# A change to a kernel

A Trainium2 kernel in raw Bass. Each change is traced through the code before it is run; then its result is given, and at the end why.

## The inputs

From the reference program:

~~~python
D_MODEL = 1024
BATCH = 1
SEQ = 256
DEPTH = 2
N_MIXERS = 2
N_RWKV_LAYERS = (DEPTH + 1) // 2
N_DSA_LAYERS = DEPTH // 2
N_META = 16
D_FF = 2816
NORM_EPS = 1e-6
HEAD_DIM = 64
ROPE_DIM = HEAD_DIM // 4
ROPE_THETA = 500000.0
RWKV_HEADS = D_MODEL // HEAD_DIM
D_DECAY_LORA = 64
D_AAA_LORA = 64
D_GATE_LORA = 160
RWKV_LN_EPS = 64e-5
ATT_HEADS = D_MODEL // HEAD_DIM
ATT_KV_HEADS = 4
ATT_GROUP = ATT_HEADS // ATT_KV_HEADS
IDX_HEADS = 8
IDX_DIM = 64
TOPK_MAX = 256
Q_BLOCK = 128
ATT_Q_W = ATT_HEADS * HEAD_DIM
ATT_KV_W = ATT_KV_HEADS * HEAD_DIM
IDX_Q_W = IDX_HEADS * IDX_DIM
ATT_SPLITS = (ATT_Q_W, ATT_Q_W + ATT_KV_W, ATT_Q_W + 2 * ATT_KV_W,
              ATT_Q_W + 2 * ATT_KV_W + IDX_Q_W, ATT_Q_W + 2 * ATT_KV_W + IDX_Q_W + IDX_DIM)
ATT_IN_W = ATT_Q_W + 2 * ATT_KV_W + IDX_Q_W + IDX_DIM + IDX_HEADS
DEPTH_2 = 1
RET_HEADS = 4
RET_DV = D_MODEL // RET_HEADS
RET_DK = RET_DV // 2
RET_CHUNK = 128
SC_WIDTH = D_MODEL
CONV_WIDTH = 3
NSA_DH = 64
WINDOW = 512
def setup_inputs(seed=0):
    out = dict(first_inputs(seed))
    for name, value in second_inputs(seed + 1).items():
        if name != "x":
            out[name + "_2"] = value
    return out
def setup_inputs(seed=0):
    import zlib
    import numpy as np
    out = dict(_drawn_inputs(seed))
    spreads = {}
    factors = {'rk_w1': 2.879,
     'rk_w2': 3.019,
     'rk_k_k': 2.696,
     'at_q_g': 8.0,
     'at_k_g': 8.0,
     'attn_norm_w_2': 3.171,
     'ret_norm_w_2': 39.097,
     'nsa_cmp_pos_2': 200.0,
     'ffn_norm_w_2': 15.925,
     'final_norm_w_2': 20.354,
     'nsa_cmp_w1_2': 3.472,
     'nsa_cmp_w2_2': 3.124}
    for name, (base, spread) in spreads.items():
        noise = np.random.default_rng([zlib.crc32(name.encode()), seed]).standard_normal(out[name].shape)
        drawn = base * np.exp(spread * noise) if base else spread * noise
        out[name] = __import__('jax').numpy.asarray(drawn.astype(out[name].dtype))
    for name, factor in factors.items():
        out[name] = (out[name] * factor).astype(out[name].dtype)
    return out
~~~

## The kernel

This version passes the check below. Parts that the changes do not touch are left out, as marked.

~~~python
from contextlib import ExitStack
import numpy as np
import concourse.bass as bass
from concourse import mybir
ALU = mybir.AluOpType
ACT = mybir.ActivationFunctionType
F32 = mybir.dt.float32
F32R = mybir.dt.float32r
AX_X = mybir.AxisListType.X
P = 128
D = 1024
DT = D // P
SEQ = 256
N_META = 16
T = SEQ + N_META
CHUNKS = [(0, N_META), (N_META, P), (N_META + P, P)]
HD = 64
# ... lines 18 to 21 left out
PER = 16
HALF = PER // 2
SPLIT_RING = 4
# ... lines 25 to 44 left out
def stage_starts():
    starts, at = [], 0
    for s, (name, kt, nt) in enumerate(STAGES):
# ... lines 48 to 56 left out
def half_at(pos):
    return 2 * (pos // PER - len([n for n in WHOLE_SLOTS if n < pos // PER])) + pos % PER // HALF
PARAMS = {}
def _param(name, columns):
    PARAMS[name] = (sum(c for _, c in PARAMS.values()), columns)
for _n, _c in (("norm", 48), ("mix", 48), ("w0", 8), ("a0", 8), ("k_k", 8), ("k_a", 8), ("r_k", 8),
               ("lnx_g", 8), ("lnx_b", 8), ("q_g", 1), ("k_g", 1), ("norm2", 8), ("ret_norm", 8),
               ("sc_conv", 24), ("cmp_pos", 32), ("ffn_norm2", 8), ("ffn_conv", 132), ("final", 8)):
    _param(_n, _c)
N_PARAM = sum(c for _, c in PARAMS.values())
# ... lines 67 to 73 stand in the diff
    _const(_n, *_s)
N_CONST = sum(int(np.prod(s)) for _, s in CONSTS.values())
EPS_RMS, EPS_LNX, EPS_RET = range(3)
def constants():
    c = {n: np.zeros((P,) + s, np.float32) for n, (_, s) in CONSTS.items()}
    r = np.arange(P)
# ... lines 80 to 85 stand in the diff
                c[name][base + d + half, base + d] = -1
                c[name][base + d, base + half + d] = 1
    for n in range(LEVELS):
        m = 1 << n
# ... lines 90 to 94 left out
    c["reset"][:] = 1
    for t0, _ in CHUNKS:
        c["reset"][:, t0] = 0
    inv = (np.float32(500000.0) ** (-np.arange(0, 16, 2, dtype=np.float32) / 16)).astype(np.float32)
    ang = (np.arange(T, dtype=np.float32)[:, None] * inv).astype(np.float32)
# ... lines 100 to 103 left out
    ang = (np.arange(SEQ, dtype=np.float32)[:, None] * theta).astype(np.float32)
    c["ret_cos"][:] = np.cos(ang).T[r % 64]
    c["ret_sin"][:] = np.sin(ang).T[r % 64]
    for n, (t0, size) in enumerate(CHUNKS):
# ... lines 108 to 120 left out
    return np.stack(out, axis=1).astype(np.float32).reshape(P, -1)
def build(nc, stream, x_in, params, consts, decay, out):
    with ExitStack() as ctx:
# ... lines 124 to 127 left out
        S = Semaphores()
# ... lines 129 to 137 left out
        rms = at_next("rms", [P, 2, T])
# ... lines 139 to 143 left out
        group = at_next("group", [P, 9664])
# ... lines 145 to 147 left out
        H = at_next("H", [P, DT, T])
        out_parts = place[0]
        T0 = at_next("T0", [P, DT, T])
        T1 = at_next("T1", [P, DT, T])
        T2 = at_next("T2", [P, DT, T])
        A = at_next("A", [P, 48, T])
# ... lines 154 to 164 left out
        ps = ctx.enter_context(nc.psum_tensor("ps", [P, 8, 512], F32))
        def const(name):
            at, shape = CONSTS[name]
            v = con[:, at:at + int(np.prod(shape))]
            return v.rearrange("p (a b) -> p a b", a=shape[0]) if len(shape) == 2 else v
        def param(name, n=0):
            at = PARAMS[name][0] + 8 * n
            return par[:, at:at + 8]
# ... lines 173 to 175 left out
        def eps(n):
            at = CONSTS["eps"][0] + n
            return con[:, at:at + 1]
        def carve(owner, *shapes):
            at, views = 0, []
            for shape in shapes:
                n = int(np.prod(shape))
                v = owner[:, at:at + n]
                if len(shape) == 2:
                    v = v.rearrange("p (a b) -> p a b", a=shape[0])
                if len(shape) == 3:
                    v = v.rearrange("p (a b c) -> p a b c", a=shape[0], b=shape[1])
                if len(shape) == 4:
                    v = v.rearrange("p (a b c d) -> p a b c d", a=shape[0], b=shape[1], c=shape[2])
                views.append(v)
                at += n
            assert at <= owner.shape[1], at
            return views
        ident, ones, head_ones = const("ident"), const("ones"), const("head_ones")
        rope_swap, ret_swap, level, tri = const("rope_swap"), const("ret_swap"), const("level"), const("tri")
        RK_ORDER = (1, 2, 0)
        RK_LEVELS = [C.bit_length() - 1 for _, C in CHUNKS]
        rk_ar, rk_bkv, rk_s, rk_sc, *rest = carve(
            group, (2, 2, T), (3, 2, T), (2, 2, HD), (2, 2), *[(6, P)] * 3, *[(4, 2, C) for _, C in CHUNKS] * 2)
        rk_tm, rk_lb, rk_lk = rest[0:3], rest[3:6], rest[6:9]
        rest = carve(T1[:, :, :].rearrange("p a t -> p (a t)"), *[(4, C) for _, C in CHUNKS] * 2)
        rk_x, rk_xt = rest[0:3], rest[3:6]
        *rk_ym, rk_z, rk_sa = carve(T2[:, :, :].rearrange("p a t -> p (a t)"), *[(4, C) for _, C in CHUNKS],
# ... lines 204 to 209 stand in the diff
        (ns_gate, ns_cmp_hid, ns_cmp_k, ns_cmp_v, ns_kc, ns_vc, ds_wi, ds_top) = carve(
            small, (2, 48), (2, 4 * N_CMP), (4 * N_CMP,), (4, HD), (N_CMP,), (HD,), (2, 8), (8,))
        ret_vt = A[:, 24:32, :].rearrange("p a t -> p (a t)")[:, 0:2048].rearrange("p (c j v) -> p c j v", c=2, j=8)
        ret_st = A[:, 32:40, :].rearrange("p a t -> p (a t)")[:, 0:2048].rearrange("p (h c q) -> p h c q", h=4, c=2)
        ret_decay = T1[:, :, :].rearrange("p a t -> p (a t)")[:, 0:2048]
        DSA_STEPS = [(c, c, t0, C, 0, at_kg[:, 0, 0:t0 + C], T1[:, c, 0:t0 + C],
                      [(k0, KC, at_vg[0:KC, kc, :]) for kc, (k0, KC) in enumerate(CHUNKS[:c + 1])], True, True)
                     for c, (t0, C) in enumerate(CHUNKS)]
        NSA_STEPS = []
        for c in range(2):
            t0, keys = N_META + c * P, (c + 1) * P
            NSA_STEPS.append((3 * c, c, t0, P, 0, ns_kc[:, :], const("neg_cmp")[:, c, :],
                              [(0, N_CMP, ns_vc[0:N_CMP, :])], True, False))
            for b in range(2):
                NSA_STEPS.append((3 * c + 1 + b, c, t0, P, 1 + b, at_kg[:, b, N_META:N_META + keys],
                                  const("neg")[:, 1 + c, N_META:N_META + keys],
# ... lines 226 to 228 left out
        def rk_level_bank(c, i):
            C = CHUNKS[c][1]
            bank, at = ((6 + i // 2, i % 2 * 256), (i, 0), (3 + i, 0))[c]
            return ps[0:C, bank, at:at + 4 * C].rearrange("p (q t) -> p q t", q=4)
        EMPTIED_BY = {"rk_o": "dve", "at_o": "dve", "mix_out": "dve", "ffn_out": "dve", "cmp_v2": "act"}
        tiles_before, act_before, dve_before, owners = [], [], [], []
# ... lines 235 to 251 left out
        FFN_NORMS = (0, 2, 3, 5, 7)
# ... lines 253 to 257 left out
        def tiles_done(name, nth=0):
            s = stage_number(name, nth)
            return tiles_before[s] + STAGES[s][2]
        @block.sync
        def _(sp):
# ... lines 263 to 294 left out
            sp.dma_start(out.rearrange("p (a t) -> p a t", a=DT), H[:, :, TB]).then_inc(S["out_stored"], 16)
            sp.wait_ge(S["out_stored"], 16)
        @block.tensor
        def _(pe):
# ... lines 299 to 308 left out
            def out_tile(bank, pos, rhs, kt, turn=None, size=T, before_k=None):
                for k in range(kt):
# ... lines 311 to 314 left out
                    if k == kt - 1:
                        mm.then_inc(S["linear_ready"], 1)
# ... lines 317 to 326 left out
            def split_out_tile(bank, pos, kt, high, low, turn=None, size=T, before_k=None):
# ... lines 328 to 350 left out
                mm.then_inc(S["linear_ready"], 1)
# ... lines 352 to 413 left out
            def norm_sum(n, k, size):
                pe.wait_ge(S["squares_ready"], DT * n + k + 1)
                mm = pe.matmul(ps[:, 4, 0:size], ones, normed[:, k, T - size:T], start=(k == 0), stop=(k == DT - 1))
                if k == DT - 1:
                    mm.then_inc(S["square_sum_ready"], 1)
            def norm_sums(n, size=T, first=DT - 2):
                for k in range(first, DT):
                    norm_sum(n, k, size)
            def per_tile(weights, source, banks, size, done):
# ... lines 423 to 428 stand in the diff
            rk_heads = [(2 * par + u, par, u, HD * par) for par in range(2) for u in range(2)]
            def rk_products(g, j, c):
                t0, C = CHUNKS[c]
                now = slice(t0, t0 + C)
# ... lines 433 to 435 left out
                for i in range(3):
                    for u in range(2):
                        n = 2 * i + u
                        mm = pe.transpose(ps[0:C, n // 4, n % 4 * P:(n % 4 + 1) * P], rk_bkv[:, i, u, now], ident)
                mm.then_inc(S["rk_turned"], 1)
                for i, bank in ((0, (2, 6)[j % 2]), (1, 4)):
# ... lines 442 to 444 left out
                    for q, par, u, p in rk_heads:
                        o = ps[0:C, bank + par, u * 256:(u + 1) * 256].rearrange("p (a t) -> p a t", a=2)[:, :, 0:C]
# ... lines 447 to 509 left out
            def attend(g, pre, steps, o_bank):
                count, chunks = len(steps), steps[-1][1] + 1
                def logits(n, c, t0, C, _, keys, *rest):
                    if n == 0:
                        pe.wait_ge(S[pre + "_staged"], g + 1)
                    else:
                        pe.wait_ge(S[pre + "_biased"], g * count + n)
# ... lines 517 to 522 left out
                def values(n, c, t0, C, _, keys, bias, parts, first, last):
                    pe.wait_ge(S[pre + "_probs"], g * count + (n + 1))
# ... lines 525 to 530 left out
                    pe.wait_ge(S[pre + "_probs_copied"], g * count + (n + 1))
# ... lines 532 to 541 left out
                for i in range(count + 1):
                    if i < count:
                        logits(*steps[i])
                    if i:
                        values(*steps[i - 1])
            pe.sem_inc(S["act_emptied"], 2)
            pe.sem_inc(S["dve_emptied"], 2)
            pe.wait_ge(S["consts_loaded"], 32)
            full = slice(0, T)
            norm_sums(0, first=0)
            feed_forward(0)
            norm_sums(1)
            for i, (name, high, low) in enumerate((("rk_r", in_high, in_low), ("rk_k", out_high, out_low),
# ... lines 555 to 558 left out
            linear("rk_w1", lambda k: T0[:, k, :])
            pe.wait_ge(S["act_emptied"], owners[tiles_done("rk_w1") - 1][1])
            linear("rk_w2", lambda k: rk_lora[:, 0, :])
            pe.wait_ge(S["rk_mixed"], 28)
# ... lines 563 to 577 stand in the diff
                for j, c in enumerate(RK_ORDER):
                    rk_products(g, j, c)
                pe.wait_ge(S["rk_masked"], g * 6 + 6)
                pe.wait_ge(S["rk_tm_copied"], g * 3 + 3)
# ... lines 582 to 587 left out
                        rk_merge(g, c, n)
                for c in range(3):
                    rk_state(g, c)
            pe.wait_ge(S["rk_y_copied"], 13)
# ... lines 592 to 598 stand in the diff
            norm_sums(3)
            feed_forward(2)
            norm_sums(4)
            normed_linear("at_in", 4)
            pe.wait_ge(S["ds_squared"], 1)
            per_tile(head_ones, lambda i: A[:, 20 + i, :], range(8), T, "ds_summed")
            pe.wait_ge(S["ds_rooted"], 1)
            per_tile(head_ones, lambda i: A[:, 28 + i, :], range(4), T, "ds_summed")
            pe.wait_ge(S["ds_normed"], 1)
            pe.wait_ge(S["ds_rooted"], 2)
            for i, first, count in ((0, 0, 8), (1, 8, 4), (2, 14, 5)):
                if i:
                    pe.wait_ge(S["ds_roped"], i)
                per_tile(rope_swap, lambda j: A[:, first + j, :], range(count), T, "ds_swapped")
            pe.wait_ge(S["ds_roped"], 3)
            for c, (t0, C) in enumerate(CHUNKS):
                for j in range(2):
                    pe.transpose(ps[0:C, c, j * P:(j + 1) * P], A[:, 12 + j, t0:t0 + C], ident)
                mm = pe.transpose(ps[0:C, c, 2 * P:3 * P], A[:, 19, t0:t0 + C], ident)
            mm.then_inc(S["ds_turned"], 1)
            pe.wait_ge(S["ds_turned_copied"], 1)
            for n, (t0, C) in enumerate(CHUNKS[1:]):
# ... lines 621 to 636 left out
            pe.wait_ge(S["act_emptied"], owners[tiles_done("ret_in") - 1][1])
# ... lines 638 to 675 left out
            pe.wait_ge(S["act_emptied"], owners[tiles_done("nsa_in") - 1][1])
# ... lines 677 to 684 left out
            pe.wait_ge(S["act_emptied"], owners[tiles_done("cmp_k1") - 1][1])
            linear("cmp_k2", lambda k: ns_cmp_hid[:, k, :], size=4 * N_CMP)
            pe.wait_ge(S["ns_blocks"], 2)
            pe.wait_ge(S["act_emptied"], owners[tiles_done("cmp_k2") - 1][1])
            linear("cmp_v1", lambda k: ns_blk[:, k, :], size=4 * N_CMP)
            pe.wait_ge(S["act_emptied"], owners[tiles_done("cmp_v1") - 1][1])
# ... lines 691 to 700 left out
            mm.then_inc(S["linear_ready"], 1)
            used_pending[0] = True
            pe.wait_ge(S["act_emptied"], owners[tile][1])
# ... lines 704 to 712 left out
        def _(act):
            def copy(o, i, scale=1.0):
                return act.activation(o, i, ACT.Copy, scale=scale)
            def linear(name, put, func=lambda i: ACT.Copy, bias=None, nth=0, size=T):
                s = stage_number(name, nth)
                for i in range(STAGES[s][2]):
                    tile = tiles_before[s] + i
                    act.wait_ge(S["linear_ready"], tile + 1)
                    kw = {} if bias is None else {"bias": bias[:, i:i + 1]}
                    act.activation(put(i), ps[:, tile % 4, 0:size], func(i), **kw).then_inc(S["act_emptied"], 1)
# ... lines 723 to 753 left out
            done = [0]
# ... lines 755 to 760 left out
            def split_linear(name, put=None, func=lambda i: ACT.Copy, size=T):
# ... lines 762 to 765 left out
                for i in range(STAGES[s][2]):
# ... lines 767 to 770 left out
                    if put:
                        act.wait_ge(S["linear_ready"], tile + 1)
                        act.activation(put(i), ps[:, tile % 4, 0:size], func(i)).then_inc(S["act_emptied"], 1)
            def input_high(n, tokens, source):
                for k in range(DT):
                    act.wait_ge(S["normed_ready"], DT * SPLIT_NORMS.index(n) + k + 1)
                    copy(in_high[:, k, tokens], source[:, k, tokens]).then_inc(S["in_high_ready"], 1)
            def feed_forward(f, size=T, tokens=slice(0, T)):
# ... lines 779 to 783 left out
                def pair(turn, p):
                    after = lambda value, step: value if turn is None else turn * step + value
                    if conv:
                        act.wait_ge(S["conved"], after(2 * p + 2, 2 * RING))
                        for half in range(2):
                            act.wait_ge(S["linear_ready"], after(base + 2 * p + half + 1, 2 * RING))
                            copy(conv_in[:, p % 2, half, TB], ps[:, (base + 2 * p + half) % 4, 0:SEQ]
                                 ).then_inc(S["act_emptied"], 1)
# ... lines 792 to 797 left out
                    else:
                        act.wait_ge(S["linear_ready"], after(base + 2 * p + 1, 2 * RING))
                        act.wait_ge(S["dve_emptied"], after(d + p - 1, RING))
                        act.activation(silu_out[:, p % 2, :], ps[:, (base + 2 * p) % 4, 0:T], ACT.Silu
                                       ).then_inc(S["act_emptied"], 1)
# ... lines 803 to 833 left out
            def attend(g, pre, steps, put):
                count = len(steps)
                chunks = steps[-1][1] + 1
                def exponentials(n, c, t0, C, _, keys, *rest):
                    act.wait_ge(S[pre + "_max"], g * count + (n + 1))
# ... lines 839 to 843 left out
                def copies(n, c, t0, C, _, keys, bias, parts, first, last):
                    act.wait_ge(S[pre + "_turned_probs"], g * count + (n + 1))
                    for kc, (k0, KC, _) in enumerate(parts):
# ... lines 847 to 852 left out
                for i in range(count + 1):
                    if i < count:
# ... lines 855 to 863 left out
            split_linear("rk_r", lambda i: A[:, i, :])
            split_linear("rk_k", lambda i: A[:, 8 + i, :])
            split_linear("rk_v", lambda i: A[:, 16 + i, :])
            linear("rk_w1", lambda i: rk_lora[:, 0, :], lambda i: ACT.Tanh)
# ... lines 868 to 882 stand in the diff
                for j, c in enumerate(RK_ORDER):
                    rk_turn(g, j, c)
                for c in range(3):
# ... lines 886 to 892 stand in the diff
            feed_forward(1)
            norm(3, T, full)
            feed_forward(2)
            begin("at_in")
            norm(4, T, full)
            input_high(4, full, T0)
            split_linear("at_in", lambda i: A[:, i, :])
            for n, (first, count) in enumerate(((20, 8), (28, 4))):
                act.wait_ge(S["ds_summed"], n + 1)
                act.activation(A[:, first:first + count, :], ps[:, 0:count, 0:T], ACT.Sqrt, bias=eps(EPS_RMS),
                               scale=1.0 / HD).then_inc(S["ds_rooted"], 1)
            act.wait_ge(S["ds_turned"], 1)
            for c, (t0, C) in enumerate(CHUNKS):
                ins = copy(at_vtm[0:C, c, :], ps[0:C, c, 0:256])
                if c:
                    ins = copy(ds_wi[:, c - 1, :], ps[:, c, 256:264], scale=8 ** -0.5 * HD ** -0.5)
            ins.then_inc(S["ds_turned_copied"], 1)
            for n in range(2):
# ... lines 911 to 913 left out
                act.activation(T0[:, :, :], ps[:, :, 0:T], ACT.Relu).then_inc(S["ds_relu"], 1)
            act.sem_inc(S["ds_o_copied"], 1)
# ... lines 916 to 946 left out
            act.wait_ge(S["w_split"], done[0])
# ... lines 948 to 956 left out
            act.wait_ge(S["linear_ready"], tile + 1)
            copy(ns_cmp_v[0:N_CMP, :, :], ps[0:N_CMP, tile % 4, 0:256].rearrange("p (a v) -> p a v", a=4)
                 ).then_inc(S["act_emptied"], 1)
            act.sem_inc(S["ns_o_copied"], 1)
# ... lines 961 to 972 left out
        def _(pool):
            def low_parts(slot, half, turn=None):
                for h in range(2):
                    value = half + h + 1
                    pool.wait_ge(S["w_high_ready"], value if turn is None else turn * 2 * RING + value)
                    pool.tensor_tensor(w_low[:, (half + h) % SPLIT_RING, :],
                                       wring[:, slot, h * HALF * P:(h + 1) * HALF * P],
                                       w_high[:, (half + h) % SPLIT_RING, :].bitcast(F32), ALU.subtract
                                       ).then_inc(S["w_split"], 1)
                pool.drain()
                pool.sem_inc(S["slots_split"], 1)
# ... lines 984 to 989 left out
            for first, count in runs:
                half = half_at(first * PER)
                with pool.Fori(0, count // RING) as turn:
                    for i in range(RING):
# ... lines 994 to 999 stand in the diff
                return dve.tensor_tensor(o, a, b, op)
            def stt(o, a, scalar, b, op0, op1):
                return dve.scalar_tensor_tensor(out=o, in0=a, scalar=scalar, in1=b, op0=op0, op1=op1)
            def tiles_of(v, n, size):
                return v.unsqueeze(2).to_broadcast([P, n, size])
            def tokens_of(v, n):
                return v.unsqueeze(1).to_broadcast([v.shape[0], n, v.shape[1]])
            def norm(n, size, tokens, gain, done="h_ready"):
                dve.drain()
                dve.wait_ge(S["rms_ready"], n + 1)
                dve.reciprocal(rms[:, 1, 0:size], rms[:, 0, 0:size])
                dve.drain()
                if n not in SPLIT_NORMS:
                    for k in range(DT):
                        stt(H[:, k, tokens], X[:, k, tokens], gain[:, k:k + 1], rms[:, 1, 0:size], ALU.mult, ALU.mult
                            ).then_inc(S[done], 1)
                    return
                f = SPLIT_NORMS.index(n)
                source = normed if n in FFN_NORMS else T0
                for k in range(DT + 1):
# ... lines 1020 to 1022 left out
                    if k:
                        dve.wait_ge(S["in_high_ready"], DT * f + k)
                        tt(in_low[:, k - 1, tokens], source[:, k - 1, tokens], in_high[:, k - 1, tokens].bitcast(F32),
                           ALU.subtract).then_inc(S["in_split"], 1)
            def split_out(source, tokens=slice(0, T)):
                for j in range(5):
# ... lines 1029 to 1032 left out
                    if j:
                        k = slice(2 * j - 2, 2 * j)
                        tt(out_low[:, k, tokens], source[:, k, tokens], out_high[:, k, tokens].bitcast(F32),
                           ALU.subtract).then_inc(S["out_split"], 1)
            def split_hidden(turn, p, tokens):
# ... lines 1038 to 1041 left out
                tt(hid_low[:, tile, tokens], hidden[:, p:p + 1, tokens], hid_high[:, tile, tokens].bitcast(F32),
                   ALU.subtract).then_inc(S["hidden_split"], 1)
            def feed_forward(s):
                base, a = tiles_before[s], act_before[s]
                with dve.Fori(0, FT // 2) as turn:
                    for p in range(2):
                        dve.wait_ge(S["linear_ready"], turn * 4 + (base + 2 * p + 2))
                        dve.wait_ge(S["act_emptied"], turn * 2 + (a + p + 1))
# ... lines 1050 to 1052 left out
            def conv_feed_forward(s):
# ... lines 1054 to 1057 left out
                dve.sem_inc(S["conved"], 4)
                with dve.Fori(0, FT // 2) as turn:
                    for p in range(2):
                        for half in range(2):
                            tap = lambda n: par[:, bass.ds(turn * 2 + (at + 44 * n + 22 * half + p), 1)]
                            src, dst = conv_in[:, p, half, :], conv_out[:, p, half, TB]
                            dve.wait_ge(S["act_emptied"], turn * 4 + (a + 2 * p + half + 1))
                            dve.tensor_scalar(dst, src[:, TB], tap(2), None, ALU.mult)
                            dve.drain()
                            stt(dst, src[:, N_META - 1:T - 1], tap(1), dst, ALU.mult, ALU.add)
                            dve.drain()
                            stt(dst, src[:, N_META - 2:T - 2], tap(0), dst, ALU.mult, ALU.add
# ... lines 1070 to 1074 left out
            def residual(name, nth=0, size=T, tokens=slice(0, T), factor=1.0):
                s = stage_number(name, nth)
                for i in range(DT):
                    tile = tiles_before[s] + i
# ... lines 1079 to 1084 stand in the diff
                dve.tensor_scalar(T2[:, :, 0:1], H[:, :, 0:1], -1.0, None, ALU.mult)
                dve.drain()
                def mix(o, m, k):
                    return stt(o, T2[:, k, :], param("mix", m)[:, k:k + 1], H[:, k, :], ALU.mult, ALU.add)
                mixed = A[:, 40:48, :]
                for i, (m, high, low) in enumerate(((0, in_high, in_low), (2, out_high, out_low),
                                                    (3, in_high, in_low))):
                    if i == 2:
                        dve.wait_ge(S["linear_ready"], tiles_done("rk_r"))
                    for j in range(6):
# ... lines 1095 to 1100 left out
                        if j >= 2:
                            k = slice(2 * j - 4, 2 * j - 2)
                            tt(low[:, k, :], mixed[:, k, :], high[:, k, :].bitcast(F32), ALU.subtract
                               ).then_inc(S["rk_mixed"], 1)
                        dve.drain()
                for m, o, before in ((1, T0, "rk_k"), (4, T1, "rk_k"), (5, T0, "rk_w1")):
                    dve.wait_ge(S["linear_ready"], tiles_done(before))
# ... lines 1108 to 1158 stand in the diff
                C = CHUNKS[c][1]
                mask = tri[0:C, :, 0:C].unsqueeze(1).to_broadcast([C, 4, 2, C])
                for i, bank, o in ((0, (2, 6)[j % 2], rk_lb[c]), (1, 4, rk_lk[c])):
                    dve.wait_ge(S["rk_products_ready"], g * 6 + (2 * j + i + 1))
                    v = ps[0:C, bank:bank + 2, :].rearrange("p b (u a t) -> p (b u) a t", u=2, a=2)[:, :, :, 0:C]
                    tt(o[0:C, :, :, :], v, mask, ALU.mult).then_inc(S["rk_masked"], 1)
            def rk_first_level(g, chunks):
                eye = lambda C: tokens_of(ident[0:C, 0:C], 4)
                for c in chunks:
                    C = CHUNKS[c][1]
                    tt(rk_xt[c][0:C, :, :], rk_lb[c][0:C, :, 0, :], tokens_of(const("level_0t")[0:C, 0:C], 4),
                       ALU.mult)
                for c in chunks:
                    C = CHUNKS[c][1]
# ... lines 1173 to 1175 left out
                for c in chunks:
                    C = CHUNKS[c][1]
                    for x in (rk_x[c][0:C, :, :], rk_xt[c][0:C, :, :]):
                        tt(x, x, eye(C), ALU.add).then_inc(S[f"rk_x{c}_added"], 1)
            def rk_level(g, n, chunks):
# ... lines 1181 to 1185 left out
                for c in chunks:
                    C = CHUNKS[c][1]
                    dve.wait_ge(S[f"rk_merge{c}_ready"], g * (RK_LEVELS[c] - 1) + n)
                    for i, x in ((1, rk_x[c][0:C, :, :]), (2, rk_xt[c][0:C, :, :])):
                        if i == 2 or n < RK_LEVELS[c] - 1:
                            tt(x, rk_level_bank(c, i), x, ALU.add).then_inc(S[f"rk_x{c}_added"], 1)
            def rk_state(g, c):
# ... lines 1193 to 1197 left out
                if c < 2:
                    dve.wait_ge(S["rk_s_ready"], g * 2 + (c + 1))
                    for par in range(2):
                        p = slice(HD * par, HD * par + HD)
                        v = ps[p, 6 + par, 0:P].rearrange("p (u v) -> p u v", u=2)
                        scale = rk_sc[p, c, :].unsqueeze(2).to_broadcast([HD, 2, HD])
                        if c:
                            tt(rk_s[p, 1, :, :], v, rk_s[p, 0, :, :], ALU.add)
                            dve.drain()
                            ins = tt(rk_s[p, 1, :, :], rk_s[p, 1, :, :], scale, ALU.mult)
                        else:
                            ins = tt(rk_s[p, 0, :, :], v, scale, ALU.mult)
                    ins.then_inc(S["rk_state_ready"], 1)
            def rk_stage(g):
                dve.wait_ge(S["rk_y_copied"], g * 3 + 1)
                for i, src in enumerate((T0[:, bass.ds(g * 2, 2), :], A[:, bass.ds(g * 2, 2), :])):
                    dve.tensor_copy(rk_ar[:, :, i, :], src)
                for i, first in enumerate((32, 8, 16)):
                    dve.tensor_copy(rk_bkv[:, i, :, :], A[:, bass.ds(g * 2 + first, 2), :])
                dve.tensor_copy(rk_sc[:, :, :], rk_end[:, 0:2, bass.ds(g * 2, 2)])
                dve.drain()
                dve.sem_inc(S["rk_staged"], 1)
            def rk_finish():
                Y = A[:, 24:32, :]
                dve.wait_ge(S["rk_y_summed"], 1)
# ... lines 1223 to 1232 stand in the diff
                                      param("lnx_b")[:, k:k + 1], ALU.mult, ALU.add)
                dve.drain()
                tt(Y, Y, H[:, :, :], ALU.add)
                dve.drain()
                tt(Y, Y, A[:, 40:48, :], ALU.mult)
                split_out(Y)
            def rope(first, count, swapped):
                tt(T0[:, 0:count, :], ps[:, 0:count, 0:T], tokens_of(const("sin"), count), ALU.mult)
                x = A[:, first:first + count, :]
                tt(x, x, tokens_of(const("cos"), count), ALU.mult)
                dve.drain()
                tt(x, x, T0[:, 0:count, :], ALU.add).then_inc(S[swapped], 1)
            def attend(g, pre, steps, gates):
                count = len(steps)
                def biased(n, c, t0, C, branch, keys, bias, *rest):
                    p = at_p[0:C, n % 2, :, 0:keys.shape[1]]
                    dve.wait_ge(S[pre + "_logits"], g * count + (n + 1))
                    stt(p, ps[0:C, 0:4, 0:keys.shape[1]], HD ** -0.5, tokens_of(bias[0:C, :], 4), ALU.mult, ALU.add
# ... lines 1251 to 1253 left out
                def weighted(n, c, t0, C, branch, keys, *rest):
                    nk, inv = keys.shape[1], at_inv[0:C, n % 2, :]
                    p = at_p[0:C, n % 2, :, 0:nk]
                    dve.wait_ge(S[pre + "_exp"], g * count + (n + 1))
# ... lines 1258 to 1262 left out
                    tt(p, p, inv.unsqueeze(2).to_broadcast([C, 4, nk]), ALU.mult).then_inc(S[pre + "_probs"], 1)
# ... lines 1264 to 1268 left out
            def ds_select(n):
# ... lines 1270 to 1290 left out
                dve.tensor_scalar(T1[:, c, :], b, -NEG, NEG, ALU.mult, ALU.add).then_inc(S["ds_selected"], 1)
# ... lines 1292 to 1317 left out
            dve.wait_ge(S["act_emptied"], owners[tiles_done("at_in") - 1][1])
# ... lines 1319 to 1333 left out
            with dve.Fori(0, 4) as g:
# ... lines 1335 to 1340 left out
                dve.sem_inc(S["ds_staged"], 1)
# ... lines 1342 to 1353 left out
            tt(A[:, 0:8, TB], A[:, 0:8, TB], T0[:, :, TB], ALU.add).then_inc(S["ret_roped"], 1)
# ... lines 1355 to 1364 left out
            tt(T0[:, :, TB], A[:, 40:48, TB], A[:, 40:48, TB], ALU.mult).then_inc(S["ret_squared"], 1)
# ... lines 1366 to 1376 left out
            dve.wait_ge(S["act_emptied"], owners[tiles_done("ret_out") - 1][1])
            tt(T2[:, :, TB], A[:, 0:8, TB], A[:, 8:16, TB], ALU.mult).then_inc(S["merged"], 1)
            dve.wait_ge(S["act_emptied"], owners[tiles_done("sc_in") - 1][1])
# ... lines 1380 to 1393 left out
            dve.wait_ge(S["act_emptied"], owners[tiles_done("sc_out") - 1][1])
            tt(A[:, 24:32, TB], A[:, 24:32, TB], A[:, 32:40, TB], ALU.mult)
            dve.drain()
            tt(T2[:, :, TB], T2[:, :, TB], A[:, 24:32, TB], ALU.add).then_inc(S["merged"], 1)
            dve.wait_ge(S["act_emptied"], owners[tiles_done("nsa_in") - 1][1])
            for kv in range(2):
                if kv:
                    dve.wait_ge(S["linear_ready"], tiles_done("cmp_k1"))
# ... lines 1402 to 1416 left out
            dve.wait_ge(S["act_emptied"], owners[tiles_done("cmp_v2") - 1][1])
            dve.drain()
            with dve.Fori(0, 4) as g:
# ... lines 1420 to 1428 left out
                dve.sem_inc(S["ns_staged"], 1)
# ... lines 1430 to 1432 left out
            dve.wait_ge(S["act_emptied"], owners[tiles_done("nsa_out") - 1][1])
# ... lines 1434 to 1501 left out
    return np.concatenate([cols[n] for n in PARAMS], axis=1)
# ... lines 1503 to 1521 left out
~~~

## The check

Each version is built for the chip and then run in the instruction-level simulator with its race detector on. The run must end, and the outputs must be finite and agree with the reference within bounds. A version can fail by a data race, a semaphore race, a deadlock, NaN or inf, wrong values, a read of memory that it has not written, or a refusal by the build. The simulator fills memory that was never written with NaN and refuses most reads of bytes that still belong to an earlier tile.

## Change 1, to the kernel above

~~~diff
--- before.py
+++ after.py
@@ -67,7 +67,7 @@
 CONSTS = {}
 def _const(name, *shape):
     CONSTS[name] = (sum(int(np.prod(s)) for _, s in CONSTS.values()), shape)
-for _n, _s in (("ident", (P,)), ("ones", (P,)), ("head_ones", (P,)), ("rope_swap", (P,)), ("ret_swap", (P,)),
+for _n, _s in (("ident", (P,)), ("ones", (P,)), ("head_ones", (P,)), ("head_pick", (30,)), ("rope_swap", (P,)), ("ret_swap", (P,)),
                ("level", (LEVELS, P)), ("level_0t", (P,)), ("tri", (2, P)), ("reset", (T,)), ("cos", (T,)), ("sin", (T,)),
                ("ret_cos", (SEQ,)), ("ret_sin", (SEQ,)), ("causal", (3, T)), ("neg", (3, T)),
                ("neg_cmp", (2, N_CMP)), ("any_cmp", (2,)), ("eps", (3,))):
@@ -80,6 +80,7 @@
     c["ident"][:] = np.eye(P)
     c["ones"][:] = 1
     c["head_ones"][:] = (r[:, None] // HD == r[None, :] // HD)
+    c["head_pick"][:] = (np.arange(30)[None, :] == 14 + r[:, None] // HD)
     for name, width, half in (("rope_swap", HD, 8), ("ret_swap", P, 64)):
         for base in range(0, P, width):
             for d in range(half):
@@ -204,6 +205,7 @@
                                     (4, HD), (4, HD))
         rk_mid, rk_mid_exp, rk_end = carve(small, (3, 8), (3, 8), (3, 8))
         (rk_lora,) = carve(group, (4, T))
+        (spread,) = carve(group[:, 2 * SPLIT_RING * HALF * P:], (16, HD))
         (at_q, at_kg, at_vg, at_p, at_pt, at_vtm, at_gg, at_max, at_sum, at_inv) = carve(
             group, (2, T), (2, T), (6, HD), (2, 4, T), (3, 4, P), (4, 256), (2, 12), (2, 4), (2, 4), (2, 4))
         (ns_blk,) = carve(group[:, 2 * SPLIT_RING * HALF * P:], (16, 4 * N_CMP))
@@ -423,6 +425,16 @@
                 for i, bank in enumerate(banks):
                     mm = pe.matmul(ps[:, bank, 0:size], weights, source(i), start=True, stop=True)
                 mm.then_inc(S[done], 1)
+            def head_sums(source, count, bank, done):
+                for i in range(count):
+                    mm = pe.matmul(ps[0:16, bank, 0:T], const("head_pick")[:, 14 - 2 * i:30 - 2 * i], source(i),
+                                   start=(i == 0), stop=(i == count - 1))
+                mm.then_inc(S[done], 1)
+            def head_values(values, banks, done):
+                for i, bank in enumerate(banks):
+                    w = spread[0:16, 2 * i:2 * i + 2, :].rearrange("p h d -> p (h d)")
+                    mm = pe.matmul(ps[:, bank, 0:T], w, values, start=True, stop=True)
+                mm.then_inc(S[done], 1)
             def settle(C):
                 if C < 32:
                     pe.sem_inc(S["few_rows_waited"], 1)
@@ -563,15 +575,17 @@
             linear("rk_a1", lambda k: T1[:, k, :])
             pe.wait_ge(S["act_emptied"], owners[tiles_done("rk_a1") - 1][1])
             linear("rk_a2", lambda k: rk_lora[:, 1, :])
+            pe.wait_ge(S["rk_kk_squared"], 1)
+            head_sums(lambda i: H[:, i, :], 8, 4, "rk_kk_summed")
             pe.wait_ge(S["rk_mixed"], 36)
             linear("rk_g1", lambda k: T0[:, k, :])
             pe.wait_ge(S["act_emptied"], owners[tiles_done("rk_g1") - 1][1])
             linear("rk_g2", lambda k: rk_lora[:, 2 + k, :])
-            pe.wait_ge(S["rk_kk_squared"], 1)
+            pe.wait_ge(S["rk_kk_inverted"], 1)
             pe.wait_ge(S["act_emptied"], owners[tiles_done("rk_g2") - 1][1])
-            per_tile(head_ones, lambda i: T1[:, i, :], range(8), T, "rk_kk_summed")
-            pe.wait_ge(S["rk_bonus_in"], 1)
-            per_tile(head_ones, lambda i: T1[:, i, :], range(8), T, "rk_bonus_summed")
+            head_values(rms[0:16, 1, :], range(8), "rk_kk_spread")
+            pe.wait_ge(S["rk_kk_normed"], 1)
+            per_tile(head_ones, lambda i: H[:, i, :], range(8), T, "rk_bonus_summed")
             pe.wait_ge(S["rk_prepared"], 1)
             with pe.Fori(0, 4) as g:
                 pe.wait_ge(S["rk_staged"], g + 1)
@@ -592,7 +606,9 @@
             pe.wait_ge(S["rk_state_ready"], 8)
             per_tile(head_ones, lambda i: A[:, 24 + i, :], range(8), T, "rk_y_summed")
             pe.wait_ge(S["rk_y_squared"], 1)
-            per_tile(head_ones, lambda i: T1[:, i, :], range(8), T, "rk_y_var")
+            head_sums(lambda i: T1[:, i, :], 8, 4, "rk_y_var")
+            pe.wait_ge(S["rk_y_inverted"], 1)
+            head_values(rms[0:16, 1, :], range(8), "rk_y_spread")
             out_linear("rk_o")
             norm_sums(2)
             feed_forward(1)
@@ -868,15 +884,15 @@
             linear("rk_w2", lambda i: A[:, 24 + i, :], lambda i: ACT.Sigmoid, param("w0"))
             linear("rk_a1", lambda i: rk_lora[:, 1, :])
             linear("rk_a2", lambda i: A[:, 32 + i, :], lambda i: ACT.Sigmoid, param("a0"))
+            act.wait_ge(S["rk_kk_clamped"], 1)
+            act.activation(rms[0:16, 0, :], rms[0:16, 0, :], ACT.Sqrt).then_inc(S["rk_kk_rooted"], 1)
             linear("rk_g1", lambda i: rk_lora[:, 2 + i, :], lambda i: ACT.Sigmoid)
             linear("rk_g2", lambda i: A[:, 40 + i, :])
-            act.wait_ge(S["rk_kk_clamped"], 1)
-            act.activation(T1[:, :, :], T1[:, :, :], ACT.Sqrt).then_inc(S["rk_kk_rooted"], 1)
             act.wait_ge(S["rk_logs_ready"], 1)
-            act.activation(T1[:, :, :], T1[:, :, :], ACT.Exp).then_inc(S["rk_exps_ready"], 1)
-            act.activation(A[:, 24:32, :], T2[:, :, :], ACT.Exp).then_inc(S["rk_exps_ready"], 1)
+            act.activation(T0[:, :, :], T0[:, :, :], ACT.Exp).then_inc(S["rk_exps_ready"], 1)
+            act.activation(A[:, 24:32, :], T1[:, :, :], ACT.Exp).then_inc(S["rk_exps_ready"], 1)
             act.drain()
-            act.activation(T2[:, :, :], T2[:, :, :], ACT.Exp, scale=-1.0).then_inc(S["rk_exps_ready"], 1)
+            act.activation(T1[:, :, :], T1[:, :, :], ACT.Exp, scale=-1.0).then_inc(S["rk_exps_ready"], 1)
             act.activation(rk_mid_exp[:, :, :], rk_mid[:, :, :], ACT.Exp).then_inc(S["rk_exps_ready"], 1)
             act.sem_inc(S["rk_y_copied"], 1)
             with act.Fori(0, 4) as g:
@@ -886,7 +902,7 @@
                     rk_state(g, c)
             begin("rk_o")
             act.wait_ge(S["rk_y_var"], 1)
-            act.activation(T1[:, :, :], ps[:, :, 0:T], ACT.Sqrt, bias=eps(EPS_LNX), scale=1.0 / HD
+            act.activation(rms[0:16, 0, :], ps[0:16, 4, 0:T], ACT.Sqrt, bias=eps(EPS_LNX)[0:16, :], scale=1.0 / HD
                            ).then_inc(S["rk_y_rooted"], 1)
             split_linear("rk_o")
             norm(2, T, full)
@@ -994,6 +1010,10 @@
                         low_parts((first + i) % RING, half + 2 * i, turn)
                 for i in range(count // RING * RING, count):
                     low_parts((first + i) % RING, half + 2 * i)
+                if first == 0:
+                    pool.wait_ge(S["rk_exps_ready"], 2)
+                    pool.tensor_tensor(A[:, 0:8, :], A[:, 0:8, :], A[:, 24:32, :], ALU.mult
+                                       ).then_inc(S["rk_r_ready"], 1)
         @block.vector
         def _(dve):
             def tt(o, a, b, op):
@@ -1079,6 +1099,8 @@
                     dve.wait_ge(S["linear_ready"], tile + 1)
                     stt(X[:, i, tokens], ps[:, tile % 4, 0:size], factor, X[:, i, tokens], ALU.mult, ALU.add
                         ).then_inc(S["dve_emptied"], 1)
+            def make_spread():
+                dve.tensor_copy(spread[0:16, :, :], ident[0:16, 0:16].unsqueeze(2).to_broadcast([16, 16, HD]))
             def rk_prepare():
                 dve.drain()
                 tt(T2[:, :, 1:T], H[:, :, 0:T - 1], H[:, :, 1:T], ALU.subtract)
@@ -1108,51 +1130,56 @@
                     for k in range(DT):
                         mix(o[:, k, :], m, k).then_inc(S["rk_mixed"], 1)
                 R, K, V, W, B, G = (A[:, 8 * i:8 * i + 8, :] for i in range(6))
-                dve.wait_ge(S["act_emptied"], owners[tiles_done("rk_g2") - 1][1])
-                tt(T0[:, :, :], K, tiles_of(param("k_k"), DT, T), ALU.mult)
-                dve.drain()
-                tt(T1[:, :, :], T0[:, :, :], T0[:, :, :], ALU.mult).then_inc(S["rk_kk_squared"], 1)
-                tt(T2[:, :, :], R, tiles_of(param("r_k"), DT, T), ALU.mult)
+                make_spread()
+                dve.drain()
+                tt(T2[:, :, :], K, tiles_of(param("k_k"), DT, T), ALU.mult)
+                dve.drain()
+                tt(H[:, :, :], T2[:, :, :], T2[:, :, :], ALU.mult).then_inc(S["rk_kk_squared"], 1)
+                dve.wait_ge(S["act_emptied"], owners[tiles_done("rk_w2") - 1][1])
+                dve.tensor_scalar(W, W, -float(np.exp(-0.5)), None, ALU.mult)
                 dve.wait_ge(S["rk_kk_summed"], 1)
-                dve.tensor_scalar(T1[:, :, :], ps[:, :, 0:T], 1e-24, None, ALU.max).then_inc(S["rk_kk_clamped"], 1)
+                dve.tensor_scalar(rms[0:16, 0, :], ps[0:16, 4, 0:T], 1e-24, None, ALU.max
+                                  ).then_inc(S["rk_kk_clamped"], 1)
+                dve.drain()
+                for k in range(DT):
+                    dve.tensor_tensor_scan(T1[:, k, :], const("reset"), A[:, 24 + k, :], 0.0, ALU.mult, ALU.add)
+                dve.wait_ge(S["act_emptied"], owners[tiles_done("rk_a2") - 1][1])
                 stt(H[:, :, :], B, -1.0, tiles_of(param("k_a"), DT, T), ALU.add, ALU.mult)
                 dve.drain()
                 stt(K, H[:, :, :], 1.0, K, ALU.add, ALU.mult)
+                for c, (t0, C) in enumerate(CHUNKS):
+                    dve.tensor_copy(rk_mid[:, c, :], T1[:, :, t0 + C // 2])
                 dve.wait_ge(S["rk_kk_rooted"], 1)
-                dve.reciprocal(T1[:, :, :], T1[:, :, :])
-                dve.drain()
-                tt(T0[:, :, :], T0[:, :, :], T1[:, :, :], ALU.mult)
-                dve.drain()
-                tt(B, B, T0[:, :, :], ALU.mult)
-                tt(T1[:, :, :], T2[:, :, :], K, ALU.mult).then_inc(S["rk_bonus_in"], 1)
-                dve.tensor_scalar(W, W, -float(np.exp(-0.5)), None, ALU.mult)
-                dve.drain()
-                for k in range(DT):
-                    dve.tensor_tensor_scan(T2[:, k, :], const("reset"), A[:, 24 + k, :], 0.0, ALU.mult, ALU.add)
+                dve.reciprocal(rms[0:16, 1, :], rms[0:16, 0, :]).then_inc(S["rk_kk_inverted"], 1)
+                dve.drain()
+                tt(H[:, :, :], R, tiles_of(param("r_k"), DT, T), ALU.mult)
+                dve.drain()
+                tt(H[:, :, :], H[:, :, :], K, ALU.mult)
+                for c, (t0, C) in enumerate(CHUNKS):
+                    tt(T1[:, :, t0:t0 + C], T1[:, :, t0:t0 + C], tiles_of(rk_mid[:, c, :], DT, C), ALU.subtract)
+                dve.wait_ge(S["linear_ready"], tiles_done("rk_g1"))
+                dve.drain()
+                tt(T0[:, :, :], T1[:, :, :], W, ALU.subtract)
+                dve.drain()
+                dve.sem_inc(S["rk_logs_ready"], 1)
+                dve.wait_ge(S["rk_kk_spread"], 1)
+                tt(T2[:, :, :], T2[:, :, :], ps[:, :, 0:T], ALU.mult).then_inc(S["rk_kk_normed"], 1)
+                dve.drain()
+                tt(B, B, T2[:, :, :], ALU.mult)
+                dve.wait_ge(S["rk_exps_ready"], 1)
+                stt(T0[:, :, :], T2[:, :, :], -1.0, T0[:, :, :], ALU.mult, ALU.mult)
                 dve.wait_ge(S["rk_bonus_summed"], 1)
                 tt(H[:, :, :], ps[:, :, 0:T], V, ALU.mult)
-                dve.drain()
-                for c, (t0, C) in enumerate(CHUNKS):
-                    dve.tensor_copy(rk_mid[:, c, :], T2[:, :, t0 + C // 2])
-                dve.drain()
-                for c, (t0, C) in enumerate(CHUNKS):
-                    tt(T2[:, :, t0:t0 + C], T2[:, :, t0:t0 + C], tiles_of(rk_mid[:, c, :], DT, C), ALU.subtract)
-                dve.drain()
-                tt(T1[:, :, :], T2[:, :, :], W, ALU.subtract)
-                dve.drain()
-                dve.sem_inc(S["rk_logs_ready"], 1)
-                dve.wait_ge(S["rk_exps_ready"], 1)
-                stt(T0[:, :, :], T0[:, :, :], -1.0, T1[:, :, :], ALU.mult, ALU.mult)
                 dve.wait_ge(S["rk_exps_ready"], 2)
-                tt(R, R, W, ALU.mult)
                 for c, (t0, C) in enumerate(CHUNKS):
                     dve.tensor_copy(rk_end[:, c, :], A[:, 24:32, t0 + C - 1])
                 dve.wait_ge(S["rk_exps_ready"], 3)
-                tt(B, B, T2[:, :, :], ALU.mult)
-                tt(K, K, T2[:, :, :], ALU.mult)
+                tt(B, B, T1[:, :, :], ALU.mult)
+                tt(K, K, T1[:, :, :], ALU.mult)
                 dve.wait_ge(S["rk_exps_ready"], 4)
                 dve.drain()
                 tt(rk_end[:, 0:2, :], rk_end[:, 0:2, :], rk_mid_exp[:, 1:3, :], ALU.mult)
+                dve.wait_ge(S["rk_r_ready"], 1)
                 dve.drain()
                 dve.sem_inc(S["rk_prepared"], 1)
             def rk_mask(g, j, c):
@@ -1223,10 +1250,12 @@
                 stt(Y, ps[:, :, 0:T], -1.0 / HD, Y, ALU.mult, ALU.add)
                 dve.drain()
                 tt(T1[:, :, :], Y, Y, ALU.mult).then_inc(S["rk_y_squared"], 1)
+                make_spread()
+                dve.drain()
                 dve.wait_ge(S["rk_y_rooted"], 1)
-                dve.reciprocal(T1[:, :, :], T1[:, :, :])
-                dve.drain()
-                tt(Y, Y, T1[:, :, :], ALU.mult)
+                dve.reciprocal(rms[0:16, 1, :], rms[0:16, 0, :]).then_inc(S["rk_y_inverted"], 1)
+                dve.wait_ge(S["rk_y_spread"], 1)
+                tt(Y, Y, ps[:, :, 0:T], ALU.mult)
                 dve.drain()
                 for k in range(DT):
                     dve.tensor_scalar(A[:, 24 + k, :], A[:, 24 + k, :], param("lnx_g")[:, k:k + 1],
~~~

### Trace

1. Diff in order.
- Constant `head_pick` [128,30]: 30 more columns of `con`.
- View `spread`: `group` columns 8192..9216.
- PE helpers: `head_sums` (`ps[0:16, 4]`) and `head_values` (banks 0..7).
- PE calls moved in the rk preparation; `rk_kk_inverted`, `rk_kk_spread`, `rk_kk_normed` are new and `rk_bonus_in` is gone.
- `rk_y_var` becomes sum, invert, spread (`rk_y_inverted`, `rk_y_spread`).
- ACT: Sqrt on `rms[0:16, 0, :]`; the Exps move to T0 and T1.
- Pool: `R *= W` after run 0, `rk_r_ready`.
- DVE: `make_spread`, `rk_prepare` reordered, `rk_finish` changed.

2. Does the arithmetic select the right heads? `head_pick[r, col]` is 1 at col = 14 + r//64. For i=0 the slice 14:30 puts ones in output rows 0 and 1; for i=3, slice 8:24, rows 6 and 7; for i=7, slice 0:16, rows 14 and 15. Eight matmuls with start only at i=0 give 16 head sums. `spread[k,h,d]` is k==h, so tile i returns row 2i + m//64. This equals what `head_ones` gave.

3. Operand legality: M=16 output at partition 0, 272 fp32 columns (1088 bytes) inside one bank. The later matmul has K=16, both operands starting at partition 0. `bias=eps(EPS_LNX)[0:16, :]` is [16,1] against 16 rows. Pool's operands are all SBUF. The 30 new columns cost 120 bytes per partition; the total cannot be formed from the visible lines.

4. Does `spread` overlap live data? The rk carve: 1088+1632+256+4 = 2980, plus 2304 = 5284, plus 2×(128+1024+1024) = 9636. `rk_lk[1]` is 7588..8612 and `rk_lk[2]` is 8612..9636, so it overlaps both. The first `spread` is consumed by `head_values`, and DVE waits `rk_kk_spread` before any `rk_mask` write. The second is written after `dve.wait_ge(S["rk_y_summed"], 1)`, whose matmuls follow all rk reads on PE; the Trainium skill's TensorE page states that matmuls complete in program order. `rk_lora` ends at 1088. `ns_blk` uses the same tail, later. Both overlaps are ordered.

5. The old wait on `act_emptied` for rk_g2 is removed from DVE's start. What now covers `tt(T2, K, ...)`? The last mix (m=5) waits `linear_ready` for rk_w1. rk_r, rk_k and rk_v each have 8 tiles; rk_w1 is tile 24 of the group and reuses the bank of rk_v tile 4. PE's own bank-reuse wait is in omitted lines; with four banks it must follow the emptying of tile 20, after all rk_k copies. ScalarE is a strict FIFO and each copy carries its increment, so K is written.

6. First H chain: `tt(H, T2, T2)` follows a drain after the mixes that read H, and increments `rk_kk_squared`. PE waits it, then reads H into bank 4. The next H write, `stt(H, B, -1.0, ...)`, stands after `rk_kk_summed`. Linear tiles use `tile % 4`, so bank 4 does not meet rk_a2 or rk_g1.

7. W: DVE waits rk_w2 emptied, scales W, and drains before the scans. Does the scan destroy T1 while rk_a1 reads it? `rk_kk_summed` comes from PE after rk_a1 and rk_a2, so T1 is free. B is read after the rk_a2 wait. `rk_mid` copies T1 after the drain between `stt(H)` and `stt(K)`; the subtraction follows another drain.

8. T0 still feeds rk_g1. `dve.wait_ge(S["linear_ready"], tiles_done("rk_g1"))` precedes `tt(T0, T1, W)`. Logs are announced after a drain. ACT then computes T0=exp(T0), A[24:32]=exp(T1), drains, T1=exp(-T1). The old T1/T2 roles map to T0/T1 and T2 keeps kk; `stt(T0, T2, -1.0, T0)` gives -kk times the exponential, as before.

9. Is there a cycle? ACT finishes rk_a2, waits `rk_kk_clamped`. That needs `rk_kk_summed`, hence PE past rk_a2, which ACT has emptied, and `rk_kk_squared`, posted early by DVE. DVE then waits `rk_kk_rooted`, which ACT posts before rk_g1. DVE waits rk_g1; PE needs `rk_mixed` 36, already posted. PE waits `rk_kk_inverted` and rk_g2 emptied; neither needs PE's later work. `rk_kk_spread`, `rk_kk_normed`, `rk_bonus_summed` follow in turn. No cycle.

10. PSUM in the same stretch: DVE's clamp of bank 4 finishes before the sqrt, reciprocal and `head_values`. Banks 0..3 are emptied through rk_g2. The bonus `per_tile` rewrites all banks after `rk_kk_normed`, carried by the DVE instruction that reads them. Its source H (R·r_k·K) was completed by the drain before `rk_logs_ready`. The final H write waits `rk_bonus_summed`.

11. Pool's multiply: `rk_exps_ready` 2 implies logs were posted, so DVE's read of R for the bonus is drained and its `T1 - W` is done. ACT's exponentials complete in order, so A[24:32] is final. DVE's `rk_end` only reads it. DVE waits `rk_r_ready` before `rk_prepared`; `rk_stage` reads R and ACT's Y copies overwrite A[24:32] only later. Can Pool's stop starve weights? rk_w1 to rk_g2 use the plain `linear`; run 0 would have to reach rk_o for a cycle. The run table is omitted, but `half_at` skips whole slots, consistent with run 0 ending before rk_w1.

12. `rk_finish`: Y² goes to T1, `rk_y_squared`; PE writes `ps[0:16, 4]` after DVE read every bank. ACT reads bank 4 and writes `rms[0:16, 0]`; DVE's reciprocal increments `rk_y_inverted` after `make_spread` and its drain. PE spreads to eight banks; DVE waits `rk_y_spread` and multiplies from PSUM. Could `out_linear("rk_o")` overwrite banks 0..3 early? Its right operand comes from `split_out(Y)`, issued after that multiply and two further drains. `rms` is next written by norm 2, downstream of rk_o.

13. `settle` treats C<32 specially on PE. Does K=16 in `head_values` meet the row-tile hazard? The Trainium skill's PSUM page warns of different row tiles writing one bank together. Here every earlier writer of the banks was awaited through ACT or DVE, and the next 128-row writer waits `rk_kk_normed` or the split of Y. The K=16 matmuls write distinct banks from the same rows, so the hazard does not arise.

14. Weighing: no fault follows from the printed lines. The riskiest new access is DVE's early read of K without its own ACT wait, closed by `dve.wait_ge(S["linear_ready"], tiles_done(before))` through PE's bank reuse; next is Pool's write of R, closed by `dve.wait_ge(S["rk_r_ready"], 1)`. The forecast is that the version passes, with residual doubt over the omitted run table and memory placement.

Verdict before the run: it passes the check (chance of passing: 82 in 100).

### Result

The version failed with a data race.

~~~text
RaceCondition: Single-core race (core 0)
READ(A_64) without proper synchronization with prior op WRITE(A_64) which is DVE instruction #201, but this READ is only synchronized with DVE instructions through #200.
Prior Instruction I-14073 : DVE TensorTensor out=[dt.float32@A_64_set+8704:[[13056, 128], [1, 2176]]] in=[dt.float32@A_64_set+8704:[[13056, 128], [1, 2176]], dt.float32@T2_63_set:[[2176, 128], [1, 2176]]] op=AluOpType.mult 
Current Instruction I-14083 : DVE TensorTensor wait:S[rk_exps_ready]>=3 out=[dt.float32@A_64_set+8704:[[13056, 128], [1, 2176]]] in=[dt.float32@A_64_set+8704:[[13056, 128], [1, 2176]], dt.float32@T1_62_set:[[2176, 128], [1, 2176]]] op=AluOpType.mult 
~~~

## Trying a fix

The message names two DVE multiplies on `A` at element offset 8704 = 32*272, which is `B`. The prior one, #201, takes `T2` and is `tt(B, B, T2[:, :, :], ALU.mult)`. The current one, waiting `rk_exps_ready` for 3, takes `T1`. The last drain, before #201, covers DVE only through #200. After #201 come waits for ACT and PE, the `T0` and `H` writes and the `rk_end` copies, but no drain; those waits do not cover #201's write. The old order had several drains between the two products; the change moved the first one behind them. One repair is a DVE drain between the products. Just before the wait for 3 it also covers the `T0`, `H` and `rk_end` writes. The neighbouring `K`, `T1`, `rk_mid` and `rk_end` chains already have drains.

~~~diff
--- before.py
+++ after.py
@@ -1174,4 +1174,5 @@
                 for c, (t0, C) in enumerate(CHUNKS):
                     dve.tensor_copy(rk_end[:, c, :], A[:, 24:32, t0 + C - 1])
+                dve.drain()
                 dve.wait_ge(S["rk_exps_ready"], 3)
                 tt(B, B, T1[:, :, :], ALU.mult)
~~~

The drain completes the first product's write to `B` before the second product reads it. It waits on no semaphore and changes no count or space, so it adds no cycle of waits. The remaining risk lies later, where the first failure may have hidden another: Pool's `rk_r_ready` against the left-out run table, the second `spread` over the masked products, and the reuse of `rms`. The printed waits order those, so passing is likely. Chance of passing: 85 in 100.

The patched version passed the check.

The run confirms that one drain between the two `B` products removes the reported race, and that no second fault in the checked run lay behind it; the patched version was not run on a chip. The patch cures the fault for the check and keeps the whole change. A drain directly after `tt(B, B, T2[:, :, :], ALU.mult)` should serve too (not run). The try said that the printed waits order Pool's `rk_r_ready` against the run table. That table is left out, so it is the passing run, not the printed lines, that shows no deadlock there.

## Why change 1 failed

Program order on DVE does not complete a write before a later DVE instruction reads it. The message applies that rule, and it agrees with the Trainium skill's VectorE page. Before the change, the drains of the scan, `rk_mid` and logs sequence protected the second product. That page also measured one intervening DVE op removing the stale read; five intervene here, so the chip likely gives right values (not run).

On a chip. Only the checker objects to this; by the code and the pages no harm to the result on a chip follows (not run).

The trace in hindsight. Step 7 looked at B only for its first reader: "B is read after the rk_a2 wait". Step 8 followed the exponentials and stopped at `stt(T0, T2, -1.0, T0)`. Steps 9 and 10 checked the later semaphores but not this pair of DVE accesses. No step set `tt(B, B, T2[:, :, :], ALU.mult)` beside `tt(B, B, T1[:, :, :], ALU.mult)`, or asked whether the waits between them cover the first product.

Listing the drains that the reordering moved would have shown the gap. Step 14's "no fault follows" is therefore false.

Step 12 also miscounts. From the PSUM multiply to `split_out(Y)` there are three printed drains, not two; its conclusion is unaffected.

To carry over. When a change reorders VectorE work in raw code, pair each VectorE write with the later VectorE reads of the same bytes and find a drain, or a wait that implies that write's completion, between them; waits on other engines' results may not serve.
